# A change to a kernel

A Trainium2 kernel in raw Bass. Each change is traced through the code before it is run; then its result is given, and at the end why.

## The inputs

From the reference program:

~~~python
D_MODEL = 1024
BATCH = 1
SEQ = 1024
DEPTH = 2
N_HEADS = D_MODEL // 128
QK_NOPE_DIM = 64
QK_ROPE_DIM = 32
QK_HEAD_DIM = QK_NOPE_DIM + QK_ROPE_DIM
V_HEAD_DIM = 64
ATTN_WIDTH = N_HEADS * V_HEAD_DIM
Q_LORA_RANK = D_MODEL // 4
KV_LORA_RANK = D_MODEL // 4
ROPE_THETA = 10000.0
Q_BLOCK = 128
FOURIER_WIDTH = D_MODEL // 2
FOURIER_GROUP_DIM = 128
N_FOURIER_GROUPS = FOURIER_WIDTH // FOURIER_GROUP_DIM
N_BRANCHES = 2
NORM_EPS = 1e-6
IN_WIDTH = (Q_LORA_RANK + KV_LORA_RANK + QK_ROPE_DIM + ATTN_WIDTH
            + 2 * FOURIER_WIDTH + N_BRANCHES * D_MODEL)
DEPTH_2 = 1
D_MIX = D_MODEL
ATT_HEADS = 8
ATT_HEAD_DIM = 64
ATT_WIDTH = ATT_HEADS * ATT_HEAD_DIM
KV_LATENT = 128
IDX_HEADS = 8
IDX_DIM = 32
TOPK_MAX = 256
SSM_WIDTH = D_MIX - ATT_WIDTH
GROUP_CH = 16
N_GROUPS = SSM_WIDTH // GROUP_CH
STATE = 64
DT_MIN = 0.001
DT_MAX = 0.1
LN_EPS = 1e-5
RMS_EPS = 1e-6
DEEPNORM_ALPHA = (2 * DEPTH_2) ** 0.25
DEEPNORM_BETA = (8 * DEPTH_2) ** -0.25
def setup_inputs(seed=0):
    out = dict(first_inputs(seed))
    for name, value in second_inputs(seed + 1).items():
        if name != "x":
            out[name + "_2"] = value
    return out
def setup_inputs(seed=0):
    import zlib
    import numpy as np
    out = dict(_drawn_inputs(seed))
    spreads = {}
    factors = {'norm_g': 4.479,
     'q_latent_g': 8.0,
     'kv_latent_g': 8.0,
     'w_uq': 3.597,
     'w_ukv': 3.25,
     'q_head_g': 8.0,
     'k_head_g': 8.0,
     'w_attn_proj': 3.245,
     'b_merge': 8.0,
     'kv_norm_g_2': 8.0,
     'w_uk_2': 3.288,
     'w_uv_2': 2.678,
     'log_dt_2': 64.0,
     'a_re_2': 64.0,
     'a_im_2': 64.0,
     'b_re_2': 64.0,
     'b_im_2': 64.0,
     'c_re_2': 64.0,
     'c_im_2': 64.0,
     'b_glu_2': 64.0,
     'ln_b_2': 5.699}
    for name, (base, spread) in spreads.items():
        noise = np.random.default_rng([zlib.crc32(name.encode()), seed]).standard_normal(out[name].shape)
        drawn = base * np.exp(spread * noise) if base else spread * noise
        out[name] = __import__('jax').numpy.asarray(drawn.astype(out[name].dtype))
    for name, factor in factors.items():
        out[name] = (out[name] * factor).astype(out[name].dtype)
    return out
~~~

## The kernel

This version passes the check below. Parts that the changes do not touch are left out, as marked.

~~~python
from contextlib import ExitStack
import numpy as np
import concourse.bass as bass
from concourse import mybir
ALU = mybir.AluOpType
ACT = mybir.ActivationFunctionType
AX = mybir.AxisListType
F32 = mybir.dt.float32
F32R = mybir.dt.float32r
P = 128
S = 1024
D = 1024
NT = S // P
KD = D // P
L = 2
H = 8
QL = KVL = 256
NOPE, ROPE, VD = 64, 32, 64
QK = NOPE + ROPE
HR = ROPE // 2
AW = H * VD
FW = 512
FG = FW // P
QF = S // 4
DF = QF + 1
EPS = 1e-6
C_PE, C_ZA, C_U, C_ZF = 512, 544, 1056, 1568
C_GA, C_GF = 2080, 3104
H_ACT = 6
N_SPLIT = 8 + 2 * KD
UNITS = H * NT
N_ROWS = KD + 4 + 2 * KD
ROUND = [1 + 2 * NT, 2 * NT, 8, NT, 4 * NT, NT + 1, 8, 0, 8, 8, 8 * KD, 2 * NT]
FIXED = [UNITS // 2, 0, UNITS // 2, 0, UNITS + 1, UNITS + 1, H + 1, 4 * H - 2]
CHUNKS = [(3, "c"), (1, "u"), (2, "up"), (1, "dft"), (1, "zf"), (1, "za")]
CHUNKS += [(4, f"gate{m}") for m in range(KD)] + [(1, "out0"), (1, "out1")]
W_SLOTS = 2
C_COLS = QL + KVL + ROPE
W_DMAS = [sum(n for n, _ in CHUNKS[s::W_SLOTS]) for s in range(W_SLOTS)]
W_TAKES = [sum(n > 0 for n, _ in CHUNKS[s::W_SLOTS]) for s in range(W_SLOTS)]
KVC = 128
IH, ID = 8, 32
TOPK = 256
CH, NG, NST = 16, 32, 64
SW = CH * NG
CL = 8
NC = S // CL
NPAIR = NG // 2
HP = NPAIR // 4
ALPHA = 2 ** 0.25
LN_EPS = 1e-5
MASKED = -3.0e38
TAKEN = -3.4e38
C2_C, C2_GA, C2_U, C2_GS = 512, 936, 1448, 1960
NIDX = C2_GA - C2_C
S5_LOADS = 4 + 2
LATE = [(t, h) for t in (1, 2, 3) for h in range(H)]
LATE += [(t, h) for t in (4, 5, 6) for h in (1, 5, 6, 7) for _ in range(2)]
START = [("x", 0)] + [s for t in range(NT - 1) for s in (("x", t + 1), ("c", t))] + [("c", NT - 1)]
def start_banks(i):
    return (1 + 2 * i) % 8, (2 + 2 * i) % 8
def qk_steps(h):
    return [1, 2, 3, 5] if h == 1 else [NT * (h - 1) + n for n in (-1, 1, 3, 5)]
QK_TURNS = {u: (h, i) for h in range(1, H) for i, u in enumerate(qk_steps(h))}
def turn_bank(h, i):
    return 4 + i if h == 0 else 7
Y_LAST = [6, 6, 2, 3, 4, 5, 6, 7]
def y_parts(m):
    return [(0, 8)] if m < 3 else [(0, 2), (m, 8)] if m < 7 else [(7, 8)]
def y_back(m):
    return 2 * max(0, m - 2) + 2 * (m == 7)
class Banks:
    def __init__(self, full, free):
        self.full, self.free = full, free
        self.n = [1] * 8
    def count(self, b):
        return self.n[b]
    def take(self, b):
        self.n[b] += 1
        return self.n[b] - 1
    def skip(self, n):
        for i in range(n):
            self.n[i % 8] += 1
class Steps:
    def __init__(self, eng, sem):
        self.eng, self.sem, self.n = eng, sem, 0
    def done(self, ins):
        ins.then_inc(self.sem, 1)
        self.n += 1
    def wait(self):
        self.eng.wait_ge(self.sem, self.n)
    def link(self, ins):
        self.done(ins)
        self.wait()
def build(nc, a, out):
    with ExitStack() as ctx:
        def sb(name, shape, dt=F32):
            return ctx.enter_context(nc.sbuf_tensor(name, shape, dt))
        def sb2(name, rounded, shape):
            with nc.sbuf_tensor(name, shape, F32) as plain:
                pass
            return plain, sb(rounded, shape, F32R)
        def sem(name):
            return ctx.enter_context(nc.semaphore(name))
        PS = ctx.enter_context(nc.psum_tensor("PS", [P, 8, 512], F32))
# ... lines 106 to 109 left out
        R2b, R2bR = sb2("R2b", "R2bR", [P, 4, 1024])
        R3a, R3aR = sb2("R3a", "R3aR", [P, 4, 1024])
        R3b, R3bR = sb2("R3b", "R3bR", [P, 4, 1024])
        W, WR = sb2("W", "WR", [P, W_SLOTS, KD * C_COLS])
# ... lines 114 to 124 left out
        ssx = sb("ssx", [P, NT])
        rsx = sb("rsx", [P, NT])
        ssc = sb("ssc", [P, 2 * NT])
        ssh = sb("ssh", [P, 2, NT, H])
# ... lines 129 to 145 left out
        V = R3a[:, :, :].rearrange("p a b -> p (a b)").rearrange("p (j c) -> p j c", j=NT)
# ... lines 147 to 158 left out
        PT = [R2b[:, 2, :], R2b[:, 3, :]]
# ... lines 160 to 178 left out
        def flat(t):
            return t[:, :, :].rearrange("p a b -> p (a b)")
# ... lines 181 to 195 left out
        U = r0[:, 0:4096].rearrange("p (j c) -> p j c", j=CL)
        U4 = r0[:, 0:4096].rearrange("p (g j c) -> p g j c", g=NG, j=CL)
        Y = U
        UT = r0[:, 4096:8192].rearrange("p (g c) -> p g c", g=NG)
# ... lines 200 to 203 left out
        def glu_weights(w, i):
            m = 4 * (i % 2) + i // 2
            return w[:, 1, 0:4096].rearrange("p (k c) -> p k c", k=4)[:, :, m * P:(m + 1) * P]
# ... lines 207 to 212 left out
        CT = flat(u_mid).rearrange("p (i q c) -> p i q c", i=2, q=NPAIR)
# ... lines 214 to 217 left out
        def part(t, lo, f, n=1024):
            return t[:, lo + n * (f % 2):lo + n * (f % 2) + n]
        G = [part(r3b, 0, f).rearrange("p (i q j c) -> p i q j c", i=2, q=HP, j=CL) for f in range(2)]
        st_ = [part(r3b, 0, f).rearrange("p (i q c) -> p i q c", i=2, q=HP) for f in range(2)]
        M1 = [part(r3b, 2048, f).rearrange("p (i q c) -> p i q c", i=2, q=HP) for f in range(2)]
        X = M1
        K16 = [R1[0:CH, 6 + f, :].rearrange("p (g c) -> p g c", g=2 * HP) for f in range(2)]
        rot = [part(r3a, 0, f).rearrange("p (i q c) -> p i q c", i=2, q=HP) for f in range(2)]
        TT = [part(r3a, 2048, f).rearrange("p (g c) -> p g c", g=2 * HP) for f in range(2)]
# ... lines 227 to 230 left out
        DT = rinv[0:CH, 0:NG]
# ... lines 232 to 240 left out
        Pb2 = [r3b[:, 0:1024], r3b[:, 1024:2048]]
        xt = [r3b[:, 2048:3072], r3b[:, 3072:4096]]
        lng, lnb = r3a[:, 0:1024], r3a[:, 1024:2048]
        att = [r3a[:, 2048:2560], r3a[:, 2560:3072]]
        olT = [r3a[:, 3072:3584], r3a[:, 3584:4096]]
# ... lines 246 to 255 left out
        GT = [part(r3bR, 0, f).rearrange("p (i q j c) -> p i q j c", i=2, q=HP, j=CL) for f in range(2)]
        c2_in = r2bR[:, 1024:2048].rearrange("p (t c) -> p t c", t=NT)
        YT = r0R[:, 0:4096].rearrange("p (j c) -> p j c", j=CL)
# ... lines 259 to 261 left out
        xres = nc.dram_tensor("xres", (S, D), F32, kind="Internal").ap()
        rsums = nc.dram_tensor("rsums", (H, S), F32, kind="Internal").ap()
# ... lines 264 to 340 left out
        s2_wv = sem("wuv_loaded")
        s2_ln = sem("ln_parameters_loaded")
        s2_nm = sem("masked_scores_ready")
        s2_xt = [sem(f"x_tile_loaded{i}") for i in range(2)]
        s2_r = sem("centred_ready")
        s2_sq = sem("ln_squares_ready")
        s2_rs = sem("ln_rstd_ready")
        s2_o = sem("out_tile_ready")
        s2_od = [sem(f"out_tile_written{i}") for i in range(2)]
        s_dve = sem("dve_steps")
        s_act = sem("act_steps")
        s_pool = sem("pool_steps")
        def unit_chunk(c):
            return 4 + c // 4 if c < 8 else 6 + (c - 8) // 2
        def loaded(eng, l, i):
            s = i % W_SLOTS
            eng.wait_ge(w_in_slot[s], 16 * (l * W_DMAS[s] + sum(n for n, _ in CHUNKS[s:i + 1:W_SLOTS])))
            return s
        def w_tile(eng, l, i, m):
            s = loaded(eng, l, i)
            return W[:, s, 0:4096].rearrange("p (k c) -> p k c", k=8)[:, :, m * P:(m + 1) * P]
        def w_row(eng, l, i, k):
            return W[:, loaded(eng, l, i), k * 512:(k + 1) * 512]
        def unit_weights(eng, l, c):
            if c < 8:
                return w_tile(eng, l, unit_chunk(c), c % 4)
            s = loaded(eng, l, unit_chunk(c))
            return W[:, s, (c % 2) * 1024:(c % 2 + 1) * 1024].rearrange("p (k c) -> p k c", k=8)
        def y_weights(w, l, m, lo, hi):
            return w[:, (6 + m) % W_SLOTS, 2048 + lo * P:2048 + hi * P]
        def y_weights_hi(l, m, lo, hi):
            return WR[:, (6 + m) % W_SLOTS, 3072 + lo * P:3072 + hi * P]
# ... lines 373 to 380 left out
            def begin(b):
                pe.wait_ge(free[b], bk.take(b))
                return PS[:, b, :]
            def turn(o, x):
                return pe.transpose(o.bitcast(F32R), x, identR[:, :])
            def weights(l, i):
                s = i % W_SLOTS
                pe.wait_ge(w_in_slot[s], 16 * (l * W_DMAS[s] + sum(n for n, _ in CHUNKS[s:i + 1:W_SLOTS])))
                return W[:, s, :]
            def k_of(slot):
                return slot[:, 0:4096].rearrange("p (k c) -> p k c", k=8)
# ... lines 392 to 492 left out
                def qk_turn(h, i):
                    pe.wait_ge(s_stage, l * 2 * H + 2 * h + i // 2 + 1)
                    b = turn_bank(h, i)
                    o = begin(b)
                    for j in range(4):
                        t = 4 * (i % 2) + j
                        mm = turn(o[:, j * P:(j + 1) * P], stageT[:, i // 2, t, :])
                        if h == i == j == 0:
                            mm.then_inc(w_used[1], 1)
                    mm.then_inc(full[b], 1)
# ... lines 503 to 518 left out
                def p_turn(u):
                    pe.wait_ge(free[2 * (u % 2)], bk.count(2 * (u % 2)))
                    for j in range(2):
                        o = begin(4 + j)
                        for k in range(4):
                            c = 4 * j + k
                            mm = turn(o[:, k * P:(k + 1) * P], PbT[u % 2][:, c * P:(c + 1) * P])
                        mm.then_inc(full[4 + j], 1)
                    pt_count.append((bk.count(4), bk.count(5)))
# ... lines 528 to 553 left out
                def follows(c):
                    return 0 < c <= 8 or c % 2 == 1
# ... lines 556 to 639 left out
            def weights2(i):
                sl = i % W_SLOTS
                pe.wait_ge(w_in_slot[sl], 16 * (L * W_DMAS[sl] + i // W_SLOTS + (3 if sl == 0 else 1)))
                return W[:, sl, :]
# ... lines 644 to 690 left out
            def gates(i, last, tiles=range(4)):
                wz = k_of(weights2(i))
                for m in tiles:
                    for n in range(2):
                        b = 2 * m + n
                        o = begin(b)
                        for k in range(KD):
                            mm = pe.matmul(o, wz[:, k, m * P:(m + 1) * P], xT[:, k, n * 512:(n + 1) * 512],
                                           start=(k == 0), stop=(k == 7))
                            if m == n == k == 0 and last is not None:
                                mm.then_inc(w_used[last], 1)
                        mm.then_inc(full[b], 1)
# ... lines 703 to 727 left out
            def s5_states(f):
                p = f % 2
                pe.wait_ge(free[1], m1_free[f])
                for i in range(2):
                    o = begin(4 + i)
                    for q in range(HP):
                        for hh in range(2):
                            mm = pe.matmul(o[hh * NST:(hh + 1) * NST, q * NC:(q + 1) * NC],
                                           M1[p][:, i, q, hh * NST:(hh + 1) * NST], UT[:, 2 * (f * HP + q) + hh, :],
                                           start=True, stop=True)
                    mm.then_inc(full[4 + i], 1)
                marks["states", f] = bk.count(5)
# ... lines 740 to 874 left out
            def p_turn2(u):
                t = u // H
                pe.wait_ge(free[2 * (u % 2)], bk.count(2 * (u % 2)))
                for j in range(2):
                    if 4 * j > t:
                        continue
                    o = begin(4 + j)
                    for c in range(4 * j, min(4 * j + 4, t + 1)):
                        mm = turn(o[:, (c % 4) * P:(c % 4 + 1) * P], Pb2T[u % 2][:, c * P:(c + 1) * P])
                    mm.then_inc(full[4 + j], 1)
                pt2[u] = (bk.count(4), bk.count(5))
            def latent_out(t, hg):
                u = H * t + 4 * hg + 3
                pe.wait_ge(free[4], pt2[u][0])
                pe.wait_ge(free[5], pt2[u][1])
                o = begin(6)
                for k in range(t + 1):
                    mm = pe.matmul(o, c2[:, k, :], PT2[hg][:, k, :], start=(k == 0), stop=(k == t))
                mm.then_inc(full[6], 1)
                ol_free[hg] = bk.count(6)
            def att_out(t):
                o = begin(7)
                if t == 0:
                    pe.wait_ge(s2_wv, 16)
                pe.wait_ge(free[6], ol_free[1])
                for h in range(H):
                    mm = pe.matmul(o[:, h * VD:(h + 1) * VD], olT[h // 4][:, (h % 4) * P:(h % 4 + 1) * P], wuv[:, h, :],
                                   start=True, stop=True)
                mm.then_inc(full[7], 1)
            def att_turn(t):
                pe.wait_ge(free[7], bk.count(7))
                o = begin(6)
                for k in range(4):
                    mm = turn(o[:, k * P:(k + 1) * P], attT[t % 2][:, k * P:(k + 1) * P])
                mm.then_inc(full[6], 1)
                turn_free[0] = bk.count(6)
            def out_half(t, n, half):
                if (n, half) == (1, 0):
                    pe.wait_ge(free[6], turn_free[0])
                    if t == 0:
                        pe.wait_ge(s2_glu, 8)
                wo = k_of(weights2(6 + n)) if t == half == 0 else k_of(W[:, n, :])
                o = begin(6 + n) if half == 0 else PS[:, 6 + n, :]
                for k in range(4 * half, 4 * half + 4):
                    mm = pe.matmul(o, mix[:, k, t * P:(t + 1) * P], wo[:, k, :], start=(k == 0), stop=(k == 7))
                if half == 1:
                    mm.then_inc(full[6 + n], 1)
# ... lines 922 to 945 left out
        def _(sp):
# ... lines 947 to 950 left out
            def parameters(l):
                for dst, name, n in [(0, "norm_g", KD), (KD, "q_latent_g", 2), (KD + 2, "kv_latent_g", 2)]:
                    sp.dma_start(rows[dst:dst + n, :], a[name][l].rearrange("(k p) -> k p", p=P)).then_inc(s_par, 16)
                sp.dma_start(rows[KD + 4:N_ROWS, :],
                             a["b_merge"][l].rearrange("b (k p) -> (b k) p", p=P)).then_inc(s_par, 16)
                sp.dma_start(gq[:, :], a["q_head_g"][l].partition_broadcast(P)).then_inc(s_par, 16)
                sp.dma_start(gk[:, :], a["k_head_g"][l].partition_broadcast(P)).then_inc(s_par, 16)
# ... lines 958 to 966 left out
                def load(dst, src):
                    sp.dma_start(dst, src).then_inc(w_in_slot[s], 16)
                def win(c0, w=512):
                    return a["w_in"][l, :, c0:c0 + w].rearrange("(k p) c -> p k c", p=P)
# ... lines 971 to 1025 left out
            def small(dst, src, q):
                sp.dma_start(dst, src).then_inc(q, 16)
            def load2(i, srcs):
                sl = i % W_SLOTS
                sp.wait_ge(w_used[sl], 1 + L * W_TAKES[sl] + i // W_SLOTS)
                for dst, src in srcs(W[:, sl, 0:4096]):
                    sp.dma_start(dst, src).then_inc(w_in_slot[sl], 16)
            def cols(c0, w):
                return lambda slot: [(slot[:, 0:KD * w].rearrange("p (k c) -> p k c", k=KD),
                                      a["w_in_2"][0, :, c0:c0 + w].rearrange("(k p) c -> p k c", p=P))]
# ... lines 1036 to 1042 left out
            def idx_cols(slot):
                dst = slot[:, 0:KD * NIDX].rearrange("p (k c) -> p k c", k=KD)
                parts, at_ = [], 0
                for c0, w in ((0, KVC), (KVC + IH * ID + ID, IH), (KVC, IH * ID + ID)):
                    parts.append((dst[:, :, at_:at_ + w], a["w_in_2"][0, :, C2_C + c0:C2_C + c0 + w]
                                  .rearrange("(k p) c -> p k c", p=P)))
                    at_ += w
                return parts
# ... lines 1051 to 1078 left out
            sp.wait_ge(full[0], marks["qlat"])
            small(lng, a["ln_g_2"][0].partition_broadcast(P), s2_ln)
            small(lnb, a["ln_b_2"][0].partition_broadcast(P), s2_ln)
            sp.wait_ge(s_xsave, 16 * (L + 1))
            for t in range(NT):
                if t >= 2:
                    sp.wait_ge(s2_od[t % 2], 16 * (t // 2))
                small(xt[t % 2], xres[t * P:(t + 1) * P, :], s2_xt[t % 2])
                if t >= 1:
                    sp.wait_ge(s2_o, t)
                    small(out[0, (t - 1) * P:t * P, :], xt[(t - 1) % 2], s2_od[(t - 1) % 2])
            sp.wait_ge(s2_o, NT)
            small(out[0, (NT - 1) * P:, :], xt[(NT - 1) % 2], s2_od[(NT - 1) % 2])
            for i in range(2):
                sp.wait_ge(s2_od[i], 16 * (NT // 2))
        @block.scalar
        def _(act):
# ... lines 1096 to 1102 left out
            def arrive(b):
                act.wait_ge(full[b], bk.take(b) + 1)
                return PS[:, b, :]
            for l in range(L):
                def x_std(t):
                    act.wait_ge(s_xin[t], 16)
                    act.wait_ge(free[t], x_done[t])
                    st.link(act.activation(xn[t], x1[:, t, :], ACT.Square, accum_out=ssx[:, t:t + 1]))
                    act.activation(ssx[:, t:t + 1], ssx[:, t:t + 1], ACT.Sqrt, bias=eps[:, :], scale=1.0 / D
                                   ).then_inc(s_std, 1)
                def rounded_for_u(k):
                    act.activation(uHi[:, k, :], hT[:, k, :], ACT.Copy).then_inc(s_uhi, 1)
                def u_weights(m):
                    if m >= 2:
                        act.wait_ge(s_uwdone, l * 3 + m - 1)
                    act.activation(uwHi[m % 2], w_tile(act, l, 1, m), ACT.Copy).then_inc(s_uwhi, 1)
# ... lines 1119 to 1184 left out
                def qk_copy(h, i):
                    o = arrive(turn_bank(h, i))
                    dst = qkT[h % 2][i // 2]
                    act.activation(dst[:, (i % 2) * 512:(i % 2 + 1) * 512], o, ACT.Copy
                                   ).then_inc(s_qkT, 1)
                def round_h(k):
                    act.activation(hTmp[k], hT[:, k, :], ACT.Copy).then_inc(s_hhi, 1)
                def in_place(k):
                    act.wait_ge(s_hlo, l * KD + k + 1)
                    act.activation(hHi[:, k, :], hT[:, k, :], ACT.Copy).then_inc(s_hin[0], 1)
                def round_weights(c):
                    w = unit_weights(act, l, c)
                    if c >= 2:
                        act.wait_ge(s_wdone, l * N_SPLIT + c - 1)
                    act.activation(wHi[c % 2], w, ACT.Copy).then_inc(s_whi, 1)
# ... lines 1200 to 1282 left out
            def flat_bank(b, lo, hi):
                return PS[:, b:b + 2, :].rearrange("p a c -> p (a c)")[:, lo:hi]
# ... lines 1285 to 1321 left out
            def silu_gates(k0, banks=range(8)):
                for b in banks:
                    o = arrive(b)
                    act.activation(mix[:, k0 + b // 2, (b % 2) * 512:(b % 2 + 1) * 512], o, ACT.Silu
                                   ).then_inc(free[b], 1)
            def s5_kernel(f):
                p = f % 2
                for i in range(2):
                    o = arrive(i)
                    act.activation(M1[p][:, i], o.rearrange("p (q c) -> p q c", q=HP), ACT.Copy).then_inc(free[i], 1)
                for i in range(2):
                    o = arrive(2 + i)
                    act.activation(K16[p][:, i:2 * HP:2, :], o[0:CH, :].rearrange("p (g c) -> p g c", g=HP), ACT.Copy
                                   ).then_inc(free[2 + i], 1)
            def s5_states(f):
                p = f % 2
                act.wait_ge(s2_R, f // 2 + 1)
                for i in range(2):
                    o = arrive(4 + i)
                    act.activation(st_[p][:, i], o.rearrange("p (q c) -> p q c", q=HP), ACT.Copy
                                   ).then_inc(free[4 + i], 1)
            def s5_outputs(f):
                for i in range(2):
                    o = arrive(6 + i)
                    g0 = 2 * HP * f
                    y = Y[:, :, g0 * CH:(g0 + 2 * HP) * CH].rearrange("p i (q h c) -> p h q i c", q=HP, h=2)
                    act.activation(y[:, i], o.rearrange("p (q i c) -> p q i c", q=HP, i=CL), ACT.Gelu_apprx_tanh
                                   ).then_inc(free[6 + i], 1)
# ... lines 1350 to 1381 left out
                act.activation(yT[:, :, i:S:CL], o.rearrange("p (k c) -> p k c", k=4), ACT.Copy).then_inc(free[i], 1)
            def glu_round(i):
                act.activation(gluHi[i % 4], glu_weights(W, i), ACT.Copy).then_inc(s2_gwhi, 1)
            for i in range(CL):
                act.wait_ge(free[i], bk.count(i))
            for k in range(4):
                act.activation(y2Hi[:, k, :], yT[:, k, :], ACT.Copy).then_inc(s2_yhi, 1)
            for b in range(8):
                o = arrive(b)
                act.activation(qT2[:, b // 2, (b % 2) * 512:(b % 2 + 1) * 512], o, ACT.Copy).then_inc(free[b], 1)
                if b == 3:
                    act.wait_ge(w_in_slot[1], 16 * (L * W_DMAS[1] + 3))
                    for i in range(4):
                        glu_round(i)
            for m in range(4):
                for n in range(2):
                    i = 2 * m + n
                    if i >= 2:
                        act.wait_ge(s2_glu, i - 1)
                    b = (4 * m + 2 * n) % 8
                    o = arrive(b)
                    act.activation(vb[i % 2], o, ACT.Identity, bias=pT[:, m:m + 1]).then_inc(free[b], 1)
                    o = arrive(b + 1)
                    act.activation(gb[i % 2], o, ACT.Sigmoid, bias=pT[:, 4 + m:5 + m]).then_inc(free[b + 1], 1)
                if m < 2:
                    for j in range(2):
                        glu_round(2 * m + 4 + j)
            o = arrive(0)
            act.activation(wukT[:, :, :], o.rearrange("p (m c) -> p m c", m=4), ACT.Copy).then_inc(free[0], 1)
            for h in range(H):
                for n in range(2):
                    b = (1 + 2 * h + n) % 8
                    o = arrive(b)
                    act.activation(qlT[:, h, n * 512:(n + 1) * 512], o, ACT.Copy, scale=64.0 ** -0.5
                                   ).then_inc(free[b], 1)
            def latent_copy(hg):
                o = arrive(6)
                act.activation(olT[hg], o, ACT.Copy).then_inc(free[6], 1)
            def ln_squares(t):
                act.wait_ge(s2_r, t + 1)
                act.activation(r2b[:, 3072:4096], xt[t % 2], ACT.Square, accum_out=rsx[:, t:t + 1]
                               ).then_inc(s2_sq, 1)
            for u in range(H * NT):
                t, h = u // H, u % H
                if u >= 1:
                    tp = (u - 1) // H
                    hp = (u - 1) % H
                    bk.take(4)
                    if tp >= 4:
                        o = arrive(5)
                        n = tp - 3
                        act.activation(PT2[hp // 4][:, 4:4 + n, (hp % 4) * P:(hp % 4 + 1) * P],
                                       o[:, 0:n * P].rearrange("p (k c) -> p k c", k=n), ACT.Copy).then_inc(free[5], 1)
                b = 2 * (u % 2)
                bk.take(b)
                act.wait_ge(s2_nm, u + 1)
                w = (t + 1) * P
                act.activation(Pb2[u % 2][:, 0:w], Pb2[u % 2][:, 0:w], ACT.Exp, scale=-1.0,
                               bias=negm[:, u:u + 1], accum_out=rsum[:, u:u + 1]).then_inc(free[b], 1)
                if h == 5:
                    latent_copy(0)
                if t >= 1 and h == 1:
                    latent_copy(1)
                if t >= 1 and h == 2:
                    bk.take(7)
                if t >= 1 and h == 3:
                    bk.take(6)
                if t >= 1 and h == 5:
                    bk.take(7)
                if t >= 1 and h == 7:
                    bk.take(6)
                if t >= 2 and h == 2:
                    ln_squares(t - 2)
            bk.take(4)
            o = arrive(5)
            act.activation(PT2[1][:, 4:8, 3 * P:4 * P], o.rearrange("p (k c) -> p k c", k=4), ACT.Copy
                           ).then_inc(free[5], 1)
            latent_copy(1)
            ln_squares(NT - 2)
            ln_squares(NT - 1)
        @block.vector
        def _(dve):
            bk = Banks(full, free)
            st = Steps(dve, s_dve)
            for q in (*full, *free, *w_used, s_xnew):
                dve.sem_inc(q, 1)
            dve.memset(eps[:, :], EPS).then_inc(s_init, 1)
            dve.memset(rows[:, :], 0.0).then_inc(s_init, 1)
            dve.memset(u_mid[:, :, :], 0.0).then_inc(s_init, 1)
            dve.wait_ge(s_init, 3)
            dve.wait_ge(s_const, 48)
            def arrive(b):
                dve.wait_ge(full[b], bk.take(b) + 1)
                return PS[:, b, :]
            for l in range(L):
                o = arrive(0)
                dve.tensor_copy(pT[:, :], o[:, 0:N_ROWS]).then_inc(free[0], 1)
                dve.wait_ge(free[0], bk.count(0))
                dve.wait_ge(s_par, 96 * l + 96)
                st.done(dve.tensor_scalar(gq[:, :], gq[:, :], float(QK) ** -0.5, None, ALU.mult))
                def norm(t):
                    dve.wait_ge(s_std, l * NT + t + 1)
                    st.link(dve.reciprocal(rsx[:, t:t + 1], ssx[:, t:t + 1]))
                    dve.tensor_scalar(xn[t], x1[:, t, :], rsx[:, t:t + 1], None, ALU.mult).then_inc(s_xn, 1)
                def u_rest(k):
                    dve.wait_ge(s_uhi, l * KD + k + 1)
                    dve.tensor_tensor(hLo[:, k, :], hT[:, k, :], uHi[:, k, :].bitcast(F32), ALU.subtract
                                      ).then_inc(s_ulo, 1)
                def u_weights_rest(m):
                    w = w_tile(dve, l, 1, m)
                    dve.wait_ge(s_uwhi, l * 4 + m + 1)
                    dve.tensor_tensor(uwLo[m % 2], w, uwHi[m % 2].bitcast(F32), ALU.subtract).then_inc(s_uwlo, 1)
                norm(0)
                for i, (what, t) in enumerate(START):
                    b = start_banks(i)
                    if what == "x":
                        if t + 1 < NT:
                            norm(t + 1)
                        for j in range(2):
                            o = arrive(b[j])
                            dve.tensor_tensor(hT[:, 4 * j:4 * j + 4, t * P:(t + 1) * P],
                                              o.rearrange("p (k c) -> p k c", k=4),
                                              pT[:, 4 * j:4 * j + 4].unsqueeze(2).broadcast_to([P, 4, P]), ALU.mult
                                              ).then_inc(free[b[j]], 1)
                        if t == NT - 1:
                            dve.wait_ge(s_xsave, 16 * l + 16)
                            for k in range(4):
                                u_rest(k)
                            u_weights_rest(0)
                        continue
                    for j in range(2):
                        bk.take(b[j])
                    dve.wait_ge(free[b[1]], bk.count(b[1]))
                    st.link(dve.reciprocal(ssc[:, 2 * t:2 * t + 2], ssc[:, 2 * t:2 * t + 2]))
                    c = c_tok[:, t, :].rearrange("p (j c) -> p j c", j=2)
                    dve.tensor_tensor(c, c, ssc[:, 2 * t:2 * t + 2].unsqueeze(2).broadcast_to([P, 2, 256]), ALU.mult
                                      ).then_inc(s_cn, 1)
                    if t == NT - 2:
                        u_weights_rest(1)
                        for k in range(4, KD):
                            u_rest(k)
                for m in range(2, 4):
                    u_weights_rest(m)
                bk.skip(ROUND[2])
                u_free = [bk.count(b) for b in range(8)]
                for t in range(NT):
                    o = arrive(t % 8)
                    dve.tensor_tensor(cT[:, :, t * P:(t + 1) * P], o.rearrange("p (k c) -> p k c", k=4),
                                      pT[:, KD:KD + 4].unsqueeze(2).broadcast_to([P, 4, P]), ALU.mult
                                      ).then_inc(free[t % 8], 1)
                for b in range(8):
                    dve.wait_ge(free[b], u_free[b])
                h2 = S // 2
                dve.tensor_tensor(once[:, :, 1:h2], uT[:, :, 1:h2], uT[:, :, S - 1:h2:-1], ALU.add)
                dve.tensor_tensor(once[:, :, h2 + 1:S], uT[:, :, 1:h2], uT[:, :, S - 1:h2:-1], ALU.subtract)
                dve.tensor_copy(once[:, :, 0:h2 + 1:h2], uT[:, :, 0:h2 + 1:h2]).then_inc(s_half, 1)
                for t in range(NT):
                    for j in range(4):
                        i = 4 * t + j
# ... lines 1541 to 1582 left out
                def head_out(h):
                    dve.wait_ge(free[2], sums_ready[h])
                    st.done(dve.reciprocal(rinv[:, NT * h:NT * h + NT], rsum[:, NT * h:NT * h + NT]))
                    o = arrive(6)
                    dst = oT[VD * (h % 2):VD * (h % 2) + VD, h // 2, :].rearrange("p (a e c) -> p e a c", e=2, c=P)
                    dve.tensor_copy(dst[:, 0], o[0:VD, :].rearrange("p (a c) -> p a c", c=P))
                    dve.tensor_copy(dst[:, 1], o[VD:P, :].rearrange("p (a c) -> p a c", c=P)).then_inc(free[6], 1)
                def qk_rest(h, i):
                    b = turn_bank(h, i)
                    o = arrive(b)
                    at_ = slice((i % 2) * 512, (i % 2 + 1) * 512)
                    dve.wait_ge(s_qkT, l * 4 * H + 4 * h + i + 1)
                    dve.tensor_tensor(qkT_lo[h % 2][i // 2][:, at_], o,
                                      qkT[h % 2][i // 2][:, at_].bitcast(F32), ALU.subtract).then_inc(free[b], 1)
                def rest_of_h(k):
                    dve.wait_ge(s_hhi, l * KD + k + 1)
                    dve.tensor_tensor(hLo[:, k, :], hT[:, k, :], hTmp[k].bitcast(F32), ALU.subtract
                                      ).then_inc(s_hlo, 1)
# ... lines 1601 to 1627 left out
                def rest(c):
                    w = unit_weights(dve, l, c)
                    dve.wait_ge(s_whi, l * N_SPLIT + c + 1)
                    dve.tensor_tensor(wLo[c % 2], w, wHi[c % 2].bitcast(F32), ALU.subtract).then_inc(s_wlo, 1)
# ... lines 1632 to 1653 left out
                def m_rest(k):
                    dve.wait_ge(s_mhi, l * KD + k + 1)
                    dve.tensor_tensor(mLo[:, k, :], mT[:, k, :], mTmp[k % 2].bitcast(F32), ALU.subtract
                                      ).then_inc(s_mlo, 1)
                def w_out_rest(i):
                    w = w_row(dve, l, 14 + i // KD, i % KD)
                    dve.wait_ge(s_ohi, l * 2 * KD + i + 1)
                    dve.tensor_tensor(woLo[i % 4], w, woHi[i % 4].bitcast(F32), ALU.subtract).then_inc(s_olo, 1)
                def whole(j, n):
                    ns = slice(n * 512, (n + 1) * 512)
                    x = (oT if j < 4 else fT)[:, j % 4, ns]
                    st.done(dve.tensor_tensor(x, yLo[j][:, ns].bitcast(F32), yHi[j][:, ns].bitcast(F32), ALU.add))
# ... lines 1666 to 1743 left out
            def v(name):
                if name not in names:
                    names[name] = scr[:, next(slot), :]
                return names[name]
            def ts(out_, in_, a1, a2, op0, op1=None):
                st.link(dve.tensor_scalar(out_, in_, a1, a2, op0, op1) if op1 is not None else
                        dve.tensor_scalar(out_, in_, a1, None, op0))
            def stt(out_, in0, c, in1, op0, op1):
                st.link(dve.scalar_tensor_tensor(out=out_, in0=in0, scalar=c, in1=in1, op0=op0, op1=op1))
            def tt(out_, in0, in1, op):
                st.link(dve.tensor_tensor(out_, in0, in1, op))
            ROUNDER = 1.5 * 2.0 ** 23
# ... lines 1756 to 1859 left out
            def wide(x):
                return x.unsqueeze(2).broadcast_to([P, NPAIR, CH])
# ... lines 1862 to 1900 left out
            def select(t, part=range(TOPK // 8)):
                for _ in part:
                    st.link(dve.max(m8, sel[t]))
                    st.link(dve.match_replace(sel[t], m8, sel[t], TAKEN))
                if TOPK // 8 - 1 not in part:
                    return
                ts(sel[t], sel[t], TAKEN, MASKED, ALU.is_gt, ALU.mult)
            def drop_lowest(t):
                last_first = sel[t][:, ::-1]
                for _ in range(((t + 1) * P - TOPK) // 8):
                    st.link(dve.max(m8, last_first))
                    st.link(dve.match_replace(last_first, m8, last_first, TAKEN))
                ts(sel[t], sel[t], TAKEN, MASKED, ALU.is_le, ALU.mult)
# ... lines 1914 to 1932 left out
            select(4, range(5, TOPK // 8))
            select(5, range(0, 21))
            scan(2)
            scan(3)
            select(5, range(21, TOPK // 8))
            select(6)
            select(7, range(0, TOPK // 8 - len(LATE) // 2))
            bk.n = list(marks["attention"])
            dve.wait_ge(s2_glu, 8)
            def att_norm(t):
                dve.wait_ge(free[2], sums2[t])
                st.link(dve.reciprocal(rinv[:, H * t:H * t + H], rsum[:, H * t:H * t + H]))
                o = arrive(7)
                dve.tensor_tensor(att[t % 2].rearrange("p (h d) -> p h d", h=H), o.rearrange("p (h d) -> p h d", h=H),
                                  rinv[:, H * t:H * t + H].unsqueeze(2).broadcast_to([P, H, VD]), ALU.mult
                                  ).then_inc(free[7], 1)
            def att_gate(t):
                o = arrive(6)
                m = mix[:, 0:4, t * P:(t + 1) * P]
                dve.tensor_tensor(m, m, o.rearrange("p (k c) -> p k c", k=4), ALU.mult).then_inc(free[6], 1)
            def residual(t, n):
                x = xt[t % 2]
                if n == 1:
                    dve.wait_ge(s2_xt[t % 2], 16 * (t // 2 + 1))
                o = arrive(6 + n)
                xx = x[:, n * 512:(n + 1) * 512]
                dve.scalar_tensor_tensor(out=xx, in0=xx, scalar=ALPHA, in1=o, op0=ALU.mult, op1=ALU.add
                                         ).then_inc(free[6 + n], 1)
                if n == 1:
                    half_free[t] = bk.count(7)
                    return
                dve.wait_ge(free[7], half_free[t])
                dve.wait_ge(free[6], bk.count(6))
                st.link(dve.tensor_reduce(ssc[:, NT + t:NT + t + 1], x, AX.X, ALU.add))
                ts(ssc[:, NT + t:NT + t + 1], ssc[:, NT + t:NT + t + 1], -1.0 / D, None, ALU.mult)
                dve.tensor_scalar(x, x, ssc[:, NT + t:NT + t + 1], None, ALU.add).then_inc(s2_r, 1)
            half_free = {}
            def layer_norm(t):
                x = xt[t % 2]
                dve.wait_ge(s2_ln, 32)
                dve.wait_ge(s2_rs, t + 1)
                stt(x, x, rsx[:, t:t + 1], lng, ALU.mult, ALU.mult)
                dve.tensor_tensor(x, x, lnb, ALU.add).then_inc(s2_o, 1)
            def turned(u):
                t, h = u // H, u % H
                n = min(4, t + 1)
                o = arrive(4)
                if t >= 4:
                    bk.take(5)
                dve.tensor_copy(PT2[h // 4][:, 0:n, (h % 4) * P:(h % 4 + 1) * P],
                                o[:, 0:n * P].rearrange("p (k c) -> p k c", k=n)).then_inc(free[4], 1)
            sums2 = {}
            for u in range(H * NT):
                t, h = u // H, u % H
                b = 2 * (u % 2)
                arrive(b)
                w = (t + 1) * P
                if h == H - 1:
                    sums2[t] = bk.count(b)
                if u >= 2:
                    bp = 2 * (u % 2)
                    dve.wait_ge(full[4 + (((u - 2) // H) >= 4)], bk.count(4 + (((u - 2) // H) >= 4)))
                dve.tensor_tensor_reduce(Pb2[u % 2][:, 0:w], PS[:, b:b + 2, :].rearrange("p a c -> p (a c)")[:, 0:w],
                                         sel[t], -1.0, 3.4e38, ALU.add, ALU.min, negm[:, u:u + 1]).then_inc(s2_nm, 1)
                if u >= 1:
                    turned(u - 1)
                for i in range(len(LATE)):
                    if LATE[i] == (t, h):
                        if i % 2 == 0:
                            st.link(dve.max(m8, sel[7]))
                        else:
                            st.link(dve.match_replace(sel[7], m8, sel[7], TAKEN))
                        if i == len(LATE) - 1:
                            ts(sel[7], sel[7], TAKEN, MASKED, ALU.is_gt, ALU.mult)
                if h == 5:
                    bk.take(6)
                if t >= 2:
                    if h == 0:
                        residual(t - 2, 0)
                    if h == 4:
                        layer_norm(t - 2)
                if t >= 1:
                    if h == 1:
                        bk.take(6)
                    if h == 2:
                        att_norm(t - 1)
                    if h == 3:
                        att_gate(t - 1)
                    if h == 6:
                        residual(t - 1, 1)
            turned(H * NT - 1)
            residual(NT - 2, 0)
            bk.take(6)
            att_norm(NT - 1)
            att_gate(NT - 1)
            layer_norm(NT - 2)
            residual(NT - 1, 1)
            residual(NT - 1, 0)
            layer_norm(NT - 1)
        @block.gpsimd
        def _(pool):
            bk = Banks(full, free)
            st = Steps(pool, s_pool)
            q3 = q_tok.rearrange("p t (h c) -> p t h c", h=H)
            pool.wait_ge(s_ident, 17)
            pool.wait_ge(s_const, 48)
            for l in range(L):
                for n in ROUND[:7]:
                    bk.skip(n)
                h2 = S // 2
                pool.wait_ge(s_half, l + 1)
                pool.tensor_tensor(fold[:, :, 0, :], once[:, :, 0:QF], once[:, :, h2:QF:-1], ALU.add)
                pool.tensor_tensor(fold[:, :, 1, :], once[:, :, 0:QF], once[:, :, h2:QF:-1], ALU.subtract)
                for e, op in ((2, ALU.subtract), (3, ALU.add)):
                    pool.tensor_tensor(fold[:, :, e, 1:QF], once[:, :, h2 + 1:h2 + QF], once[:, :, S - 1:h2 + QF:-1], op)
                pool.memset(fold[:, :, 2, 0:1], 0.0)
                pool.tensor_copy(fold[:, :, 3, 0:1], once[:, :, h2 + QF:h2 + QF + 1])
                pool.tensor_copy(u_mid[:, :, 0:1], once[:, :, QF:QF + 1]).then_inc(s_fold, 1)
                pool.wait_ge(s_hrs, l + 1)
                qs, ks = stage[:, 0, :, 0:QK], stage[:, 1, :, 0:QK]
                pool.memset(stage[:, :, :, QK:P], 0.0)
                x1p, x2p = qs[:, :, NOPE:NOPE + HR], qs[:, :, NOPE + HR:QK]
                def over(gain, n):
                    return gain.unsqueeze(1).broadcast_to([P, NT, n])
                for h in range(H):
                    rq = rsh[:, 0, :, h:h + 1]
                    rk = rsh[:, 1, :, h:h + 1]
                    if h == 1:
                        pool.wait_ge(full[4], bk.count(4))
                        pool.wait_ge(full[5], bk.count(5))
                    elif h >= 2:
                        pool.wait_ge(full[7], bk.count(7) - 2)
                    st.link(pool.tensor_tensor(qs, q3[:, :, h, :], rq.broadcast_to([P, NT, QK]), ALU.mult))
                    st.link(pool.tensor_tensor(qs, qs, over(gq[:, :], QK), ALU.mult))
                    st.done(pool.tensor_tensor(rtp[:, 0], x1p, cosT[:, :, :], ALU.mult))
                    st.done(pool.tensor_tensor(rtp[:, 1], x2p, sinT[:, :, :], ALU.mult))
                    st.done(pool.tensor_tensor(rtp[:, 2], x2p, cosT[:, :, :], ALU.mult))
                    st.link(pool.tensor_tensor(rtp[:, 3], x1p, sinT[:, :, :], ALU.mult))
                    st.link(pool.tensor_tensor(x1p, rtp[:, 0], rtp[:, 1], ALU.subtract))
                    pool.tensor_tensor(x2p, rtp[:, 2], rtp[:, 3], ALU.add).then_inc(s_stage, 1)
                    if h == 1:
                        pool.wait_ge(full[6], bk.count(6))
                    if h >= 1:
                        pool.wait_ge(full[7], bk.count(7))
                    st.link(pool.tensor_tensor(ks[:, :, 0:NOPE], k_tok[:, :, h, :],
                                               rk.broadcast_to([P, NT, NOPE]), ALU.mult))
                    st.link(pool.tensor_tensor(ks[:, :, 0:NOPE], ks[:, :, 0:NOPE], over(gk[:, 0:NOPE], NOPE),
                                               ALU.mult))
                    pool.tensor_tensor(ks[:, :, NOPE:QK], kro[:, :, :], rk.broadcast_to([P, NT, ROPE]), ALU.mult
                                       ).then_inc(s_stage, 1)
                    for i in range(4):
                        bk.take(turn_bank(h, i))
                for k in range(H_ACT, KD):
                    pool.wait_ge(s_hlo, l * KD + k + 1)
                    pool.tensor_tensor(hHi[:, k, :], hT[:, k, :], hLo[:, k, :].bitcast(F32), ALU.subtract
                                       ).then_inc(s_hin[1], 1)
                for b, n in enumerate(FIXED):
                    if b != 7:
                        bk.n[b] += n - (b > 3)
                bk.take(7)
                for n in ROUND[7:]:
                    bk.skip(n)
            pool.wait_ge(s_xnew, L + 1)
            pool.memset(kiz, 0.0).then_inc(s2_kz, 1)
            pool.wait_ge(s2_prep, 1)
            def mul(o, x, y):
                st.done(pool.tensor_tensor(o, x, y, ALU.mult))
            def add(o, x, y, op=ALU.add):
                return pool.tensor_tensor(o, x, y, op)
            def prep(f):
                p = f % 2
                if f == 0:
                    pool.wait_ge(free[7], marks["C"][0])
                    pool.wait_ge(free[0], marks["C"][1])
                if f >= 2:
# ... lines 2108 to 2137 left out
            def skip(f):
                p = f % 2
                if f >= 1:
                    pool.wait_ge(s2_K, f)
                pool.wait_ge(free[3], marks["kernel", f])
                gs = slice(2 * HP * f, 2 * HP * (f + 1))
                st.link(pool.tensor_tensor(dtmp, ident[0:CH, 0:CH].unsqueeze(1).broadcast_to([CH, 2 * HP, CH]),
                                           DT[:, gs].unsqueeze(2).broadcast_to([CH, 2 * HP, CH]), ALU.mult))
                add(K16[p][:, :, 0:CH], K16[p][:, :, 0:CH], dtmp).then_inc(s2_K, 1)
            def rotations(f):
                R, T = (x[:, 0:2048].rearrange("p (f i q c) -> p f i q c", f=2, i=2, q=HP) for x in (r3a, r3b))
                R0_, R1_, W0, W1 = R[:, :, 0], R[:, :, 1], T[:, :, 0], T[:, :, 1]
                def first(i):
                    return s5c[:, i, f * HP:(f + 2) * HP].rearrange("p (f q) -> p f q", f=2).unsqueeze(3)
# ... lines 2152 to 2182 left out
            def rotate(f):
                p = f % 2
                R = rot[p]
                W0, W1 = M1[p][:, 0], M1[p][:, 1]
                pool.wait_ge(free[5], marks["states", f])
                sr, si = st_[p][:, 0], st_[p][:, 1]
                mul(W0, R[:, 0], sr)
                mul(W1, R[:, 1], si)
                st.wait()
                st.link(add(W0, W0, W1))
                mul(W1, R[:, 0], si)
                mul(sr, R[:, 1], sr)
                st.wait()
                add(W1, W1, sr, ALU.subtract).then_inc(s2_w, 1)
            def rotate_back(f):
                p = f % 2
                pool.wait_ge(s2_z, f + 1)
                m = NC - 1
                zr, zi = st_[p][:, 0, :, 0:m], st_[p][:, 1, :, 0:m]
                Rr, Ri = rot[p][:, 0, :, 0:m], rot[p][:, 1, :, 0:m]
                X0, X1 = X[p][:, 0, :, 1:NC], X[p][:, 1, :, 1:NC]
                st.done(pool.memset(X[p][:, 0, :, 0:1], 0.0))
                st.done(pool.memset(X[p][:, 1, :, 0:1], 0.0))
                mul(X0, Rr, zr)
                mul(X1, Ri, zr)
                st.wait()
                mul(zr, Ri, zi)
                mul(zi, Rr, zi)
                st.wait()
                st.link(add(X0, X0, zr, ALU.subtract))
                add(X1, X1, zi).then_inc(s2_X, 1)
            prep(0)
            prep(1)
            pool.wait_ge(s2_acc, (NT - 2) * IH)
            st.link(pool.memset(TT[0], 0.0))
            pool.memset(TT[1], 0.0).then_inc(s2_TT0, 1)
            pool.wait_ge(s2_TT0, 1)
            for f in (0, 2):
                if f:
                    rotations(f)
                    prep(f)
                    prep(f + 1)
                skip(f)
                skip(f + 1)
                if f == 0:
                    rotations(f)
                for step in (rotate, rotate_back):
                    step(f)
                    step(f + 1)
            for k in range(4):
                pool.wait_ge(s2_yhi, k + 1)
                pool.tensor_tensor(y2Lo[:, k, :], yT[:, k, :], y2Hi[:, k, :].bitcast(F32), ALU.subtract
                                   ).then_inc(s2_ylo, 1)
            def glu_rest(i):
                pool.wait_ge(s2_gwhi, i + 1)
                pool.tensor_tensor(glu_weights(WR, i), glu_weights(W, i), gluHi[i % 4].bitcast(F32), ALU.subtract
                                   ).then_inc(s2_gwlo, 1)
            for i in range(4):
                glu_rest(i)
            for m in range(4):
                for n in range(2):
                    i = 2 * m + n
                    b, c = marks["glu", i]
                    pool.wait_ge(free[b], c)
                    y = mix[:, 4 + m, n * 512:(n + 1) * 512]
                    st.link(pool.tensor_tensor(vb[i % 2], vb[i % 2], gb[i % 2], ALU.mult))
                    pool.tensor_tensor(y, y, vb[i % 2], ALU.mult).then_inc(s2_glu, 1)
                if m < 2:
                    for j in range(2):
                        glu_rest(2 * m + 4 + j)
            var, y, y2 = ssx[:, 0:1], ssx[:, 1:2], ssx[:, 2:3]
            for t in range(NT):
                pool.wait_ge(s2_sq, t + 1)
                st.link(pool.tensor_scalar(var, rsx[:, t:t + 1], 1.0 / D, LN_EPS, ALU.mult, ALU.add))
                st.link(pool.tensor_scalar(y.bitcast(mybir.dt.int32), var.bitcast(mybir.dt.int32), -0.5, 1597463007.0,
                                           ALU.mult, ALU.add))
                for i in range(4):
                    st.link(pool.tensor_tensor(y2, y, y, ALU.mult))
                    st.link(pool.tensor_tensor(y2, y2, var, ALU.mult))
                    st.link(pool.tensor_scalar(y2, y2, -0.5, 1.5, ALU.mult, ALU.add))
                    if i < 3:
                        st.link(pool.tensor_tensor(y, y, y2, ALU.mult))
                pool.tensor_tensor(rsx[:, t:t + 1], y, y2, ALU.mult).then_inc(s2_rs, 1)
def tables():
    inv = 10000.0 ** (-np.arange(HR, dtype=np.float32) / HR)
    ang = np.arange(S, dtype=np.float32)[:, None] * inv[None].astype(np.float32)
    d = np.arange(P, dtype=np.float64)
    pd = 2 * np.pi * ((d[:, None] * d[None]) % P) / P
    i, c = np.arange(QF)[:, None], np.arange(DF)[None]
    def angle(freq):
        return 2 * np.pi * (i * freq % S).astype(np.float64) / S
    seq = np.concatenate([np.cos(angle(2 * c)), np.cos(angle(2 * c + 1)),
                          -np.sin(angle(2 * c + 2)), -np.sin(angle(2 * c + 1))])
    seq[2 * QF] = 1 - 2.0 * (c[0] % 2)
    seq[3 * QF] = 2.0 * (c[0] % 2) - 1
    f = np.float32
    return {
        "c_ident": np.eye(P, dtype=f),
        "c_cos": np.cos(ang.astype(np.float64)).astype(f), "c_sin": np.sin(ang.astype(np.float64)).astype(f),
        "c_tri": np.where(np.arange(P)[None] <= np.arange(P)[:, None], 0, MASKED).astype(f),
        "c_dft_d": np.concatenate([np.cos(pd), np.sin(pd)], 1).astype(f),
        "c_dft_s": (seq / np.sqrt(S * P)).astype(f),
    }
def kernel(**inputs):
    import concourse.bacc as _bacc
    from concourse.bass_utils import run_bass_kernel_spmd as _run
    nc = _bacc.Bacc("TRN2", target_bir_lowering=False, num_devices=1)
    arrays, a = {}, {}
    for name, v in {**inputs, **tables()}.items():
        v = np.ascontiguousarray(v)
        arrays[f"in_{name}"] = v
        a[name] = nc.dram_tensor(f"in_{name}", v.shape, mybir.dt.from_np(v.dtype), kind="ExternalInput").ap()
    out = nc.dram_tensor("out_0", (1, S, D), F32, kind="ExternalOutput").ap()
    build(nc, a, out)
    r = _run(nc, [arrays], core_ids=[0])
    return r.results[0]["out_0"]
~~~

## The check

Each version is built for the chip and then run in the instruction-level simulator with its race detector on. The run must end, and the outputs must be finite and agree with the reference within bounds. A version can fail by a data race, a semaphore race, a deadlock, NaN or inf, wrong values, a read of memory that it has not written, or a refusal by the build. The simulator fills memory that was never written with NaN and refuses most reads of bytes that still belong to an earlier tile. The race detector takes semaphore waits and drains, with what follows from them, as order. Queue order serves between TensorE's matmuls and transposes, except in the row-tile case below; on another engine it does not order a compute instruction's write after an earlier compute instruction's read, whatever the distance. It also counts as data races, when nothing orders them, two engines on one PSUM bank and 32-partition quadrant, reads included; two matmuls from different row tiles of one tiling mode into one bank and quadrant; and two Pool instructions in which different Q7 cores both read or both write the same 16 partitions, the cores being counted from each operand's start partition. A wait on an engine's compute instruction covers its earlier compute instructions. Most reads of SBUF or PSUM bytes last written under another tensor's name are refused, padding included.

## Change 1, to the kernel above

~~~diff
--- before.py
+++ after.py
@@ -1458,6 +1458,7 @@
                            ).then_inc(free[5], 1)
             latent_copy(1)
             ln_squares(NT - 2)
+            act.wait_ge(s2_sq, NT - 1)
             ln_squares(NT - 1)
         @block.vector
         def _(dve):
@@ -2009,8 +2010,6 @@
                 if t >= 2:
                     if h == 0:
                         residual(t - 2, 0)
-                    if h == 4:
-                        layer_norm(t - 2)
                 if t >= 1:
                     if h == 1:
                         bk.take(6)
@@ -2025,7 +2024,6 @@
             bk.take(6)
             att_norm(NT - 1)
             att_gate(NT - 1)
-            layer_norm(NT - 2)
             residual(NT - 1, 1)
             residual(NT - 1, 0)
             layer_norm(NT - 1)
@@ -2263,6 +2261,13 @@
                     if i < 3:
                         st.link(pool.tensor_tensor(y, y, y2, ALU.mult))
                 pool.tensor_tensor(rsx[:, t:t + 1], y, y2, ALU.mult).then_inc(s2_rs, 1)
+                if t < NT - 1:
+                    x = xt[t % 2]
+                    pool.wait_ge(s2_rs, t + 1)
+                    pool.wait_ge(s2_ln, 32)
+                    st.link(pool.tensor_scalar(x, x, rsx[:, t:t + 1], None, ALU.mult))
+                    st.link(pool.tensor_tensor(x, x, lng, ALU.mult))
+                    pool.tensor_tensor(x, x, lnb, ALU.add).then_inc(s2_o, 1)
 def tables():
     inv = 10000.0 ** (-np.arange(HR, dtype=np.float32) / HR)
     ang = np.arange(S, dtype=np.float32)[:, None] * inv[None].astype(np.float32)
~~~

### Trace

1. Hunks in order.
- ACT tail: adds `act.wait_ge(s2_sq, NT - 1)` between `ln_squares(6)` and `ln_squares(7)`; touches `s2_sq`, `r2b[:, 3072:4096]`, `rsx`.
- DVE loop: removes `layer_norm(t - 2)` at h == 4 (tiles 0..5), with its waits `s2_ln` ≥ 32, `s2_rs` ≥ t+1, its `stt` link and its `s2_o` increment.
- DVE tail: removes `layer_norm(6)`; `layer_norm(7)` stays.
- Pool tail: for t = 0..6 adds three in-place instructions on `xt[t % 2]`, reading `rsx[:, t]`, `lng`, `lnb`, waiting on `s2_rs` and `s2_ln`, incrementing `s2_o`.

2. ACT wait. `ln_squares` increments `s2_sq` once per call: tiles 0..5 in the loop, 6 in the tail, so 7 is reached by `ln_squares(6)`. Both Squares write `r2b[:, 3072:4096]`, and the wait orders the two. In the loop, is write after write still ordered? `ln_squares(t)` waits `s2_r` ≥ t+1, from `residual(t, 0)`, after `residual(t, 1)`, which waits `s2_xt[t % 2]`. SP issues that load after `s2_od` of tile t-2, which follows Pool's `s2_o` for t-2, hence `s2_sq` ≥ t-1. That covers only Square(t-2). Square(t-1) runs at u = 8(t+1)+2; the Exp at the next u increments `free[b]`, PE refills on it, DVE `arrive(b)` follows, and ACT waits `s2_nm` for later units. A wait on the later Exp covers the earlier Square, which closes it.

3. Writer of `xt` before Pool. Pool at t waits `s2_sq` ≥ t+1: the Square read of `xt[t % 2]` is complete, and it waited `s2_r` ≥ t+1 on the centring `tensor_scalar`. Both the read after write and the write after ACT's read are ordered. `pool.wait_ge(s2_rs, t + 1)` orders the pointer scalar after its writer; `st.link` separates the three operations. `lng`, `lnb` arrive by two DMAs, 32 on `s2_ln`. All operands are fp32 in SBUF from partition 0, legal for GpSimd, each core on its own 16 partitions.

4. Loads and stores. SP order: load 0, load 1, wait `s2_o` ≥ 1, store 0, wait `s2_od[0]` ≥ 16, load 2, wait `s2_o` ≥ 2, store 1, and so on. Tile 0: `residual(0, 1)` at (1, 6), `residual(0, 0)` at (2, 0), Square at ACT (2, 2), then Pool. `residual(1, 1)` at (2, 6) needs load 1 only. `residual(2, 1)` at (3, 6) needs load 2, hence `s2_o` ≥ 1 from Pool, which depends on DVE (2, 0). Tail: `residual(7, 1)` waits `s2_xt[1]` ≥ 64, load 7 needs store 5, needing Pool tile 5, from Square(5) at ACT (7, 2). Load 7 precedes SP's wait for `s2_o` ≥ 7. Pool's earlier `s2_glu` work is waited for by DVE before the loop. No cycle appears.

5. Two engines now increment `s2_o`: Pool seven times, DVE once. Can `sp.wait_ge(s2_o, 7)` be met by six Pool increments plus DVE's? `layer_norm(7)` waits `s2_rs` ≥ 8, given by Pool's final `tensor_tensor(rsx[:, 7:8], ...)` at t = 7. On Pool, the `lnb` add of tile 6 precedes it. The Trainium skill, "GPSIMD Engine Reference", warns that consecutive Pool instructions are no barrier between cores, but an instruction completes only when all eight cores finish it, and the check states that a wait on an engine's compute instruction covers its earlier compute instructions. DVE's increment thus follows the seventh Pool increment, and values 1..7 each have one source.

6. Removed waits. `s2_ln` ≥ 32 remains in `layer_norm(7)`, now DVE's only reader of `lng`. The removed `s2_rs` waits ordered DVE after Pool. Does DVE touch bytes that Pool uses? DVE writes `ssc[:, NT + t]`, not `ssx`; its `xt` writes follow the load chain of step 4. `bk` counts are untouched, and `st` recounts itself. The removed `stt` link also separated DVE operations: `xt` slot reuse goes through DMA semaphores, and `m8` and `sel[7]` have their own links.

7. Slot aliasing. `xt` is `r3b[:, 2048:4096]`, `Pb2` is `r3b[:, 0:2048]`, disjoint. `lng`, `lnb` occupy `r3a[:, 0:2048]`, apart from `att` and `olT`. Pool reads the same names DVE read before. The Square scratch against `c2` and `PT2` is defined in lines left out and is unchanged.

8. Pool neighbours. Tile t's `lnb` add is followed by `wait_ge(s2_sq, t + 2)` and a write of `var`, whose last read `y2 * var` was linked. `y`, `y2` reads by the `rsx` write are now covered by the new `s2_rs` wait. The arithmetic stays (x · rstd) · `lng` + `lnb` in fp32.

9. No fault is found. The riskiest access is the shared `s2_o` count at 7 and 8, closed by `dve.wait_ge(s2_rs, t + 1)` in `layer_norm(7)`. The version is forecast to pass.

Verdict before the run: it passes the check (chance of passing: 85 in 100).

### Result

The version passed the check. It also gave the right result on a Trainium2 chip.

## Why change 1 passed

A near version failed with a data race:

~~~text
RaceCondition: Single-core race (core 0)
WRITE(R2b) without proper synchronization with prior op WRITE(R2b) which is Activation instruction #1193, but this WRITE is only synchronized with Activation instructions through #1192.
Prior Instruction I-14646 : ACT Activation wait:S[centred_ready]>=7 out=[dt.float32@R2b_set+3072:[[4096, 128], [1, 1024]], dt.float32@rsx_set+6:[[8, 128], [1, 1]]] in=[dt.float32@R3b_set+2048:[[4096, 128], [1, 1024]], 0, 1, 0] func=ActivationFunctionType.Square  update:S[ln_squares_ready]++1
[cut]
~~~

From that version to this one:

~~~diff
--- before.py
+++ after.py
@@ -1459,4 +1459,5 @@
             latent_copy(1)
             ln_squares(NT - 2)
+            act.wait_ge(s2_sq, NT - 1)
             ln_squares(NT - 1)
         @block.vector
~~~

The weak place is the pair `ln_squares(NT - 2)`, `ln_squares(NT - 1)`, adjacent on ScalarE and both writing the scratch `r2b[:, 3072:4096]`.

Before the change, `layer_norm(NT - 2)` protected them. Its `dve.wait_ge(s2_rs, t + 1)` (7) came after Pool's `wait_ge(s2_sq, 7)`, and it stood before `residual(NT - 1, 0)`, whose `s2_r` increment (8) releases the last Square. The change removes that call. Of the remaining routes, the one through the load of tile 7, the store of tile 5 and `s2_o` ≥ 6 gives only `s2_sq` ≥ 6. The one through the last `latent_copy(1)`, `att_out` and `att_norm(NT - 1)` reaches only the copy just before tile 6's Square, which is likely the message's #1192.

The near version's message names the prior write: I-14646, waiting `centred_ready>=7`, with `rsx_set+6` and input `R3b_set+2048` (`xt[0]`), which is tile 6's Square. The later write is cut off; it is likely tile 7's, synchronized only "through #1192".

The rule comes from the message and the check: two writes of the same bytes on ScalarE need a wait or an explicit drain between them, and queue order does not count. `act.wait_ge(s2_sq, NT - 1)` supplies it, since tile 6's Square is the seventh increment. Inside the loop, later Exp instructions and the `s2_nm` waits separate the Squares.

No printed line reads the scratch as a result, so harm from the near version on a chip is doubtful (not run).

The trace in hindsight. Step 2 decided it: it counted `s2_sq` to 7 at tile 6's Square, and saw that the load chain reaches only the Square two tiles back. Step 6 listed the removed `s2_rs` waits but missed that the one in `layer_norm(6)` had ordered these two Squares, so the added wait was never tied to the removal. Step 9 ranked the shared `s2_o` count as riskiest, while the near run points at the scratch. Step 2's PE refill and step 7's aliasing with `c2` and `PT2` rested on left-out lines; the pass settles both, and step 5's `s2_o` count, for the race detector.

To carry over. When a block moves to another engine, follow each wait it took along through to third engines: it may have been the only order between two adjacent writes of one scratch buffer. Check the loop's tail separately, where no other instructions stand between those writes.
